# A change to a kernel

A Trainium2 kernel in Tile for eight cores. Each change is traced through the code before it is run; then its result is given, and at the end why.

## The inputs

From the reference program:

~~~python
D_MODEL = 1024
BATCH = 1
SEQ = 1024
DEPTH = 2
MIX_WIDTH = D_MODEL
POOL_WIDTH = D_MODEL // 4
SG_WIDTH = D_MODEL // 4
SB_WIDTH = D_MODEL // 2
POOL_WINDOWS = (2, 4, 8, 16)
N_POOL_GROUPS = len(POOL_WINDOWS)
POOL_GW = POOL_WIDTH // N_POOL_GROUPS
CHUNK = 128
SG_HEADS = 4
SG_HD = SG_WIDTH // SG_HEADS
SB_HD = 64
SB_HEADS = SB_WIDTH // SB_HD
Q_BLOCK = 128
IN_COLS = POOL_WIDTH + 2 * SG_WIDTH + 3 * SB_WIDTH
D_FF = 4 * D_MODEL
EPS = 1e-6
kernel_name = "hybrid_pool_sgmlp_stickbreak_block"
_drawn_inputs = setup_float32
def setup_float32(seed: int = 0) -> dict:
    key = jax.random.key(0)
    ks = jax.random.split(key, 16)
    f32 = jnp.float32
    nrm = lambda k, shape, s: jax.random.normal(k, shape, f32) * s
    return {
        "x": jax.random.normal(ks[0], (BATCH, SEQ, D_MODEL), f32),
        "norm1": 1.0 + nrm(ks[1], (DEPTH, D_MODEL), 0.02),
        "w_in": nrm(ks[2], (DEPTH, D_MODEL, IN_COLS), D_MODEL ** -0.5),
        "pool_w": nrm(ks[3], (DEPTH, N_POOL_GROUPS, POOL_GW, POOL_GW), POOL_GW ** -0.5),
        "pool_scale": 1.0 + nrm(ks[4], (DEPTH, POOL_WIDTH), 0.02),
        "sg_norm": 1.0 + nrm(ks[5], (DEPTH, SG_WIDTH), 0.02),
        "sg_w": nrm(ks[6], (DEPTH, SG_HEADS, CHUNK, CHUNK), 0.5 * CHUNK ** -0.5),
        "sg_b": 1.0 + nrm(ks[7], (DEPTH, SG_HEADS, CHUNK), 0.1),
        "w_out": nrm(ks[8], (DEPTH, MIX_WIDTH, D_MODEL), MIX_WIDTH ** -0.5),
        "norm2": 1.0 + nrm(ks[9], (DEPTH, D_MODEL), 0.02),
        "w_up": nrm(ks[10], (DEPTH, D_MODEL, D_FF), D_MODEL ** -0.5),
        "w_down": nrm(ks[11], (DEPTH, D_FF, D_MODEL), 0.5 * D_FF ** -0.5),
        "final_norm": 1.0 + nrm(ks[12], (D_MODEL,), 0.02),
    }
def setup_float32(seed=0):
    import zlib
    import numpy as np
    out = dict(_drawn_inputs(seed))
    spreads = {}
    factors = {'norm1': 3.154, 'pool_scale': 6.15, 'sg_norm': 8.0, 'norm2': 4.087, 'final_norm': 2.892}
    for name, (base, spread) in spreads.items():
        noise = np.random.default_rng([zlib.crc32(name.encode()), seed]).standard_normal(out[name].shape)
        drawn = base * np.exp(spread * noise) if base else spread * noise
        out[name] = __import__('jax').numpy.asarray(drawn.astype(out[name].dtype))
    for name, factor in factors.items():
        out[name] = (out[name] * factor).astype(out[name].dtype)
    return out
def setup_inputs():
    return {k: jnp.asarray(v).astype(jnp.bfloat16) for k, v in setup_float32(0).items()}
~~~

## The kernel

This version passes the check below.

~~~python
import numpy as np
import ml_dtypes
import concourse.bass as bass
from concourse import mybir
from concourse.masks import make_identity
from contextlib import ExitStack
A = mybir.ActivationFunctionType
O = mybir.AluOpType
BF = mybir.dt.bfloat16
F32 = mybir.dt.float32
I32 = mybir.dt.int32
G = [list(range(8))]
D = 1024
EPS = 1e-6
POOL_W = (2, 4, 8, 16)
RSQRT_MAGIC = 0x5F3759DF
def input_shard_spec():
    c = ("core_a", "core_b", "hbm")
    return {
        "w_up": (None, None, c),
        "w_down": (None, c, None),
        "sg_w": (None, None, "hbm", None),
        "sg_b": (None, None, "hbm"),
    }
def _tables():
    tab = np.zeros((8, 128, 516), np.float32)
    s = np.concatenate([np.arange(64), np.arange(-32, 0)])[:, None]
    t = np.arange(64)[None, :]
    for c in range(8):
        for h in range(2):
            for i, w in enumerate(POOL_W):
                cnt = np.minimum(t + 64 * c + 512 * h + 1, w)
                tab[c, 0:96, 256 * h + 64 * i:256 * h + 64 * i + 64] = ((t - s >= 0) & (t - s < w)) / cnt - (t == s)
        tab[c, :, 512] = c % 2
        tab[c, :, 513] = 1 - c % 2
        tab[c, :, 514] = (np.arange(128) // 64) == c % 2
    return tab.astype(ml_dtypes.bfloat16).reshape(8 * 128, 516)
def kernel(tc, ins, outs):
    nc = tc.nc
    out = outs[0]
    tab_d = nc.inline_tensor(_tables(), name="tab")
    pid = nc.sync.partition_id()
    gpid = nc.gpsimd.partition_id()
    with ExitStack() as st:
        cst = st.enter_context(tc.sbuf_pool(name="cst", bufs=1))
        wp = st.enter_context(tc.sbuf_pool(name="wp", bufs=1))
        sb = st.enter_context(tc.sbuf_pool(name="sb", bufs=2))
        at = st.enter_context(tc.sbuf_pool(name="at", bufs=3))
        pp = st.enter_context(tc.psum_pool(name="pp", bufs=1))
        banks = {"f": 2, "z": 2, "t": 1, "s": 3}
        def ps(tag, dtype=F32):
            n = 512 if dtype == F32 else 1024
            return pp.tile([128, n], dtype, tag=tag, name="ps_" + tag, bufs=banks[tag])
        x0 = sb.tile([128, D], BF, name="x0", tag="fo", bufs=1)
        for h in range(2):
            nc.sync.dma_start(out=x0[64 * h:64 * h + 64, :], in_=ins["x"][0][bass.ds(pid * 64 + 512 * h, 64), :])
        vecs = cst.tile([44, 128], BF, name="vecs")
        r0 = 0
        for nm, n in (("norm1", 16), ("norm2", 16), ("pool_scale", 4)):
            nc.scalar.dma_start(out=vecs[r0:r0 + n, :], in_=ins[nm][:, :].flatten().rearrange("(k p) -> k p", p=128))
            r0 += n
        nc.scalar.dma_start(out=vecs[36:44, :], in_=ins["final_norm"][:].rearrange("(k p) -> k p", p=128))
        SYNC = mybir.DependencyInfo(mybir.DependencyClass.Sync, mybir.DependencyReason.DATA)
        W = [{}, {}]
        PARTS = {"q": ("w_in", ((768, 512),), 2), "k": ("w_in", ((1280, 512),), 2), "v": ("w_in", ((1792, 512),), 2),
                 "va": ("w_in", ((512, 256), (0, 256)), 4), "u": ("w_in", ((256, 256),), 4),
                 "o": ("w_out", ((0, 1024),), 1), "up": ("w_up", ((0, 512),), 2), "dn": ("w_down", ((0, 1024),), 1)}
        def load(l, nm, dep=None):
            src, parts, step = PARTS[nm]
            s = ins[src][l].rearrange("(k p) c -> p k c", p=128)
            kk = s.shape[1]
            t = wp.tile([128, kk, sum(n for _, n in parts)], BF, name="w" + nm)
            o = 0
            for c0, n in parts:
                for k0 in range(0, kk, step):
                    d = nc.sync.dma_start(out=t[:, k0:k0 + step, o:o + n], in_=s[:, k0:k0 + step, c0:c0 + n])
                    if last[0] is not None:
                        tc.add_manual_dep(d.ins, last[0].ins.name, SYNC)
                    if (c0, k0 + step) == (parts[-1][0], kk):
                        W[l][nm] = t
                    yield
                o += n
        def loads(l, names):
            for nm in names:
                yield from load(l, nm)
        gsg, pw, sgb, raws = [], [], [], []
        def small_loads(l):
            t = cst.tile([64, 256], BF, name=f"gsg{l}")
            nc.sync.dma_start(out=t[:], in_=ins["sg_norm"][l:l + 1, :].broadcast_to([64, 256]))
            gsg.append(t)
            t = cst.tile([128, 2, 128], BF, name=f"pw{l}")
            nc.gpsimd.memset(t[:], 0.0)
            for e in range(2):
                nc.sync.dma_start(out=t[64 * e:64 * e + 64, :, 64 * e:64 * e + 64],
                                    in_=ins["pool_w"][l].rearrange("(j e) c d -> e c j d", e=2)[e])
            pw.append(t)
            t = cst.tile([128, 2, 64], BF, name=f"sgb{l}")
            for e in range(2):
                nc.sync.dma_start(out=t[64 * e:64 * e + 64, :, :],
                                    in_=ins["sg_b"][l].rearrange("(j e) t -> e j t", e=2)[e].unsqueeze(0).broadcast_to([64, 2, 64]))
            sgb.append(t)
            raw = cst.tile([64, 4, 128], BF, name=f"sgw{l}")
            nc.sync.dma_start(out=raw[:], in_=ins["sg_w"][l].rearrange("h t s -> t h s"))
            raws.append(raw)
        last = [None]
        for _ in loads(0, ("q", "k", "v")):
            pass
        tab = cst.tile([128, 516], BF, name="tab_s")
        nc.sync.dma_start(out=tab[:], in_=tab_d[bass.ds(pid * 128, 128), :])
        small_loads(0)
        for _ in loads(0, ("va", "u")):
            pass
        small_loads(1)
        ident = cst.tile([128, 128], BF, name="ident")
        make_identity(nc, ident[:])
        dmask = cst.tile([128, 128], BF, name="dmask")
        nc.gpsimd.memset(dmask[:], 0.0)
        nc.gpsimd.affine_select(out=dmask[:], in_=dmask[:], compare_op=O.is_ge, fill=-30000.0,
                                base=-1, pattern=[[-1, 128]], channel_multiplier=1)
        zeros = cst.tile([128, 1], BF, name="zeros")
        nc.gpsimd.memset(zeros[:], 0.0)
        onesD = cst.tile([128, 128], BF, name="onesD")
        nc.vector.memset(onesD[:], 1.0 / D)
        ones = cst.tile([64, 128], F32, name="ones")
        nc.vector.memset(ones[:], 1.0)
        identf = cst.tile([64, 64], F32, name="identf")
        nc.vector.tensor_copy(identf[:], ident[0:64, 0:64])
        mhalf = cst.tile([128, 1], F32, name="mhalf")
        nc.vector.memset(mhalf[:], -0.5)
        mone = cst.tile([64, 1], F32, name="mone")
        nc.vector.memset(mone[:], -1.0)
        xT = [cst.tile([128, 8, 64], F32, name=f"xT{h}") for h in range(2)]
        p = ps("t", BF)
        for k in range(8):
            nc.tensor.transpose(p[:, 128 * k:128 * k + 128], x0[:, 128 * k:128 * k + 128], ident[:])
        for h in range(2):
            nc.vector.tensor_copy(xT[h][:], p[:].rearrange("p (k t) -> p k t", k=8)[:, :, 64 * h:64 * h + 64])
        p = ps("s", BF)
        nc.tensor.transpose(p[:, 0:44], vecs[:], ident[0:44, 0:44])
        vT = cst.tile([128, 44], F32, name="vT")
        nc.vector.tensor_copy(vT[:], p[:, 0:44])
        g1 = [vT[:, 8 * l:8 * l + 8] for l in range(2)]
        g2 = [vT[:, 16 + 8 * l:24 + 8 * l] for l in range(2)]
        psc = [vT[:, 32 + 2 * l:34 + 2 * l] for l in range(2)]
        gf = vT[:, 36:44]
        sgT = []
        par = cst.tile([128, 4], F32, name="par")
        nc.vector.tensor_copy(par[:], tab[:, 512:516])
        warm = cst.tile([1, 1], F32, name="warm")
        nc.scalar.activation(out=warm[:], in_=mone[0:1, :], func=A.Sigmoid)
        def small_params(l):
            raw = raws[l]
            cat = cst.tile([64, 4, 128], BF, name=f"sgc{l}", tag="sgc")
            tmp = sb.tile([64, 4, 64], BF, name="sgx", tag="zn", bufs=1)
            nc.vector.tensor_scalar(out=tmp[:], in0=raw[:, :, 0:64], scalar1=par[0:64, 1:2], scalar2=None, op0=O.mult)
            nc.vector.scalar_tensor_tensor(out=cat[:, :, 0:64], in0=raw[:, :, 64:128], scalar=par[0:64, 0:1], in1=tmp[:],
                                           op0=O.mult, op1=O.add)
            nc.vector.tensor_scalar(out=cat[:, :, 64:128], in0=raw[:, :, 0:64], scalar1=par[0:64, 0:1], scalar2=None, op0=O.mult)
            nc.gpsimd.affine_select(out=cat[:, :, 0:64], in_=cat[:, :, 0:64], compare_op=O.is_ge, fill=0.0, base=0,
                                    pattern=[[0, 4], [-1, 64]], channel_multiplier=1)
            yield 0, 3.0, SIDE
            p = ps("s", BF)
            for h in range(4):
                nc.tensor.transpose(p[:, 64 * h:64 * h + 64], cat[:, h, :], ident[0:64, 0:64])
            t = cst.tile([128, 4, 64], BF, name=f"sgT{l}")
            nc.vector.tensor_copy(t[:].rearrange("p a b -> p (a b)"), p[:, 0:256])
            sgT.append(t)
            yield 0.2, 0, SIDE
        S = {}
        CHAIN, SIDE, FILL = 0, 1, 2
        def mm(*args, **kw):
            last[0] = nc.tensor.matmul(*args, **kw)
        def bc(ap, n):
            return ap.unsqueeze(2).broadcast_to([128, 8, n])
        def pre(H, g, nm):
            xg = sb.tile([128, 8, 64], BF, name="xg" + nm)
            nc.vector.tensor_tensor(out=xg[:], in0=xT[H][:], in1=bc(g, 64), op=O.mult)
            sq = sb.tile([128, 8, 64], BF, name="sq")
            nc.scalar.activation(out=sq[:], in_=xT[H][:], func=A.Square)
            return xg, sq
        def stats(sq, expo, nm):
            p = ps("s")
            for k in range(8):
                mm(p[0:64, 0:1], lhsT=sq[:, k, :], rhs=onesD[:, 0:1], start=(k == 0), stop=(k == 7))
            m = sb.tile([64, 1], F32, name="ms")
            nc.vector.tensor_scalar(out=m[:], in0=p[0:64, 0:1], scalar1=EPS, scalar2=None, op0=O.add)
            c = sb.tile([64, 1], F32, name="col" + nm)
            nc.gpsimd.tensor_tensor(out=c[:], in0=m[:], in1=expo[0:64, :], op=O.pow)
            dg = sb.tile([64, 64], F32, name="dg")
            nc.gpsimd.tensor_scalar(out=dg[:], in0=identf[:], scalar1=c[:], scalar2=None, op0=O.mult)
            return c, dg
        def spread(dg, nm):
            p = ps("s")
            mm(p[:, 0:64], lhsT=ones[:], rhs=dg[:], start=True, stop=True)
            r = sb.tile([128, 64], F32, name="row" + nm)
            nc.scalar.copy(r[:], p[:, 0:64])
            return r
        def L1(l, H):
            w = W[l]
            while "v" not in w:
                yield 0, 0.3, CHAIN
            hT, sq = pre(H, g1[l], "1")
            yield 0, 0.7, CHAIN
            rc, dg = stats(sq, mhalf, "1")
            src = sb.tile([64, 3, 8, 64], BF, name="src")
            p1 = ps("s")
            for c, nm in enumerate("qk"):
                for j in range(4):
                    for k in range(8):
                        mm(p1[:, 256 * c + 64 * j:256 * c + 64 * j + 64], lhsT=w[nm][:, k, 128 * j:128 * j + 128], rhs=hT[:, k, :],
                           start=(k == 0), stop=(k == 7))
            r = spread(dg, "1")
            p2 = ps("s")
            for j in range(4):
                for k in range(8):
                    mm(p2[:, 64 * j:64 * j + 64], lhsT=w["v"][:, k, 128 * j:128 * j + 128], rhs=hT[:, k, :],
                       start=(k == 0), stop=(k == 7))
            for p, c0, n in ((p1, 0, 2), (p2, 2, 1)):
                for e in range(2):
                    dst = src[:, c0:c0 + n].rearrange("p c (j e) t -> p (c j) e t", e=2)[:, :, e, :]
                    nc.vector.tensor_tensor(out=dst, in0=p[64 * e:64 * e + 64, 0:256 * n].rearrange("p (a t) -> p a t", t=64),
                                            in1=r[64 * e:64 * e + 64, :].unsqueeze(1).broadcast_to([64, 4 * n, 64]), op=O.mult)
            qkv = sb.tile([64, 3, 8, 64], BF, name=f"qkv{H}", bufs=2 - H)
            with tc.collective(replica_groups=G, shared_outs=[qkv[:]], sems=1, stream=f"s{H}") as cc:
                n = cc.remote_dma_broadcast_einops(qkv[:], src[:], remote_sem=cc.sems[0], rearrange="R p c S f -> S p c R f")
                cc.wait_inc(cc.sems[0], n, acquire=[qkv[:]])
            S["qkv", l, H] = qkv
            streams.append(Stream(gate(l, H, hT, r, rc), SIDE, now[0], H))
            yield 3.5, 4.5, CHAIN
        def gelu(t, shape, nm):
            C3 = 0.044715
            a = sb.tile(shape, F32, name="ga" + nm, bufs=1)
            nc.scalar.activation(out=a[:], in_=t[:], func=A.Square)
            nc.gpsimd.tensor_scalar(out=a[:], in0=a[:], scalar1=C3, scalar2=1.0, op0=O.mult, op1=O.add)
            nc.gpsimd.tensor_tensor(out=a[:], in0=a[:], in1=t[:], op=O.mult)
            nc.scalar.activation(out=a[:], in_=a[:], func=A.Sigmoid, scale=2 * (2 / np.pi) ** 0.5)
            z = sb.tile(shape, F32, name="gz" + nm)
            nc.gpsimd.tensor_tensor(out=z[:], in0=a[:], in1=t[:], op=O.mult)
            return z
        def gate(l, H, hT, r, rc):
            w = W[l]
            while "u" not in w:
                yield 0, 0.5, SIDE
            p = ps("s")
            for k in range(8):
                mm(p[0:64, :], lhsT=hT[:, k, :], rhs=w["va"][:, k, :], start=(k == 0), stop=(k == 7))
            zn = sb.tile([64, 256], F32, name="zn", bufs=1)
            nc.scalar.mul(zn[:], p[0:64, 0:256], rc[:])
            acat = sb.tile([96, 256], BF, name="acat")
            vs = sb.tile([96, 256], BF, name="vs")
            nc.scalar.mul(acat[0:64, :], p[0:64, 256:512], rc[:])
            nc.scalar.mul(vs[64:96, :], p[32:64, 256:512], rc[32:64, :])
            pu = ps("s")
            for j in range(2):
                for k in range(8):
                    mm(pu[:, 64 * j:64 * j + 64], lhsT=w["u"][:, k, 128 * j:128 * j + 128], rhs=hT[:, k, :],
                       start=(k == 0), stop=(k == 7))
            un = sb.tile([128, 2, 64], F32, name="un", bufs=1)
            nc.vector.tensor_tensor(out=un[:], in0=pu[:, 0:128].rearrange("p (j t) -> p j t", j=2),
                                    in1=r[:].unsqueeze(1).broadcast_to([128, 2, 64]), op=O.mult)
            zv = gelu(zn, [64, 256], "v")
            uT = gelu(un, [128, 2, 64], "u")
            yield 3.0, 2.0, SIDE
            ms = sb.tile([64, 1], F32, name="msg")
            jk = sb.tile([64, 256], BF, name="jk", bufs=1)
            nc.vector.tensor_tensor_reduce(out=jk[:], in0=zv[:], in1=zv[:], scale=1.0 / 256, scalar=EPS,
                                           op0=O.mult, op1=O.add, accum_out=ms[:])
            rg = sb.tile([64, 1], F32, name="rsg")
            nc.gpsimd.tensor_tensor(out=rg[:], in0=ms[:], in1=mhalf[0:64, :], op=O.pow)
            yield 0, 1.0, SIDE
            nc.vector.scalar_tensor_tensor(out=vs[0:64, :], in0=zv[:], scalar=rg[:], in1=gsg[l][:], op0=O.mult, op1=O.mult)
            vcat = sb.tile([128, 256], BF, name="vcat")
            nc.gpsimd.tensor_copy(vcat[0:64, :], vs[0:64, :])
            hv = sb.tile([96, 9, 256], BF, name="hv")
            if H == 0:
                nc.gpsimd.memset(hv[:, 0, :], 0.0)
            else:
                while ("hl", l) not in S:
                    yield 0, 0.5, SIDE
                nc.gpsimd.tensor_copy(hv[64:96, 0, :], S["hl", l][64:96, :])
                nc.gpsimd.memset(hv[0:64, 0, :], 0.0)
            with tc.collective(replica_groups=G, shared_outs=[hv[:]], sems=1, stream=f"g{H}") as cc:
                n = cc.remote_dma_broadcast_einops(hv[:, 1:9, :], vs[:], remote_sem=cc.sems[0], repeat="R p f -> S p R f")
                cc.wait_inc(cc.sems[0], n, acquire=[hv[:, 1:9, :]])
            yield 0, 5.0, SIDE
            nc.gpsimd.tensor_copy(vcat[64:128, :], hv[0:64, bass.ds(gpid, 1), :].rearrange("p a f -> p (a f)"))
            nc.gpsimd.tensor_copy(acat[64:96, :], hv[64:96, bass.ds(gpid, 1), :].rearrange("p a f -> p (a f)"))
            if H == 0:
                S["hl", l] = sb.tile([96, 256], BF, name="hl", bufs=1)
                nc.gpsimd.tensor_copy(S["hl", l][64:96, :], hv[64:96, 8, :])
            yield 0, 0.8, SIDE
            yT = sb.tile([128, 4, 64], BF, name="yT")
            p = ps("s")
            for g in range(4):
                mm(p[64 * (g % 2):64 * (g % 2) + 64, 64 * (g // 2):64 * (g // 2) + 64],
                   lhsT=acat[:, 64 * g:64 * g + 64], rhs=tab[0:96, 256 * H + 64 * g:256 * H + 64 * g + 64],
                   start=True, stop=True)
            dT = sb.tile([128, 2, 64], BF, name="dT")
            nc.scalar.copy(dT[:].rearrange("p a b -> p (a b)"), p[:, 0:128])
            p = ps("s")
            for h in range(4):
                mm(p[64 * (h % 2):64 * (h % 2) + 64, 64 * (h // 2):64 * (h // 2) + 64],
                   lhsT=vcat[:, 64 * h:64 * h + 64], rhs=sgT[l][:, h, :], start=True, stop=True)
            sv = sb.tile([128, 2, 64], F32, name="sv", bufs=1)
            nc.vector.tensor_tensor(out=sv[:], in0=p[:, 0:128].rearrange("p (j t) -> p j t", j=2), in1=sgb[l][:], op=O.add)
            nc.gpsimd.tensor_tensor(out=yT[:, 2:4, :], in0=sv[:], in1=uT[:], op=O.mult)
            yield 0.6, 0.6, SIDE
            p = ps("s")
            for j in range(2):
                mm(p[:, 64 * j:64 * j + 64], lhsT=pw[l][:, j, :], rhs=dT[:, j, :], start=True, stop=True)
            for j in range(2):
                nc.scalar.mul(yT[:, j, :], p[:, 64 * j:64 * j + 64], psc[l][:, j:j + 1])
            S["yT", l, H] = yT
            yield 0.1, 0, SIDE
        def AT(l, H):
            while ("vg", l, 0) not in S and H == 1:
                yield 0, 0.5, CHAIN
            qkv = S["qkv", l, H]
            p = ps("t", BF)
            for b in range(4):
                nc.tensor.transpose(p[:, 64 * b:64 * b + 64], qkv[:, 2, 2 * b:2 * b + 2, :].rearrange("p a b -> p (a b)"), ident[0:64, 0:64])
            vg = sb.tile([128, 4, 2, 64], BF, name=f"vg{H}", bufs=2 - H)
            S["vg", l, H] = vg
            ys = sb.tile([128, 8, 64], BF, name="ys")
            st_ = {}
            def s1(i):
                m = at.tile([128, D + 1], F32, name="m")
                q = qkv[:, 0, 2 * (i % 4):2 * (i % 4) + 2, :].rearrange("p a b -> p (a b)")
                for hh in range(H, -1, -1):
                    w_ = 512 if hh < H else 128 * (i % 4 + 1)
                    p = ps("z")
                    mm(p[:, 0:w_], lhsT=q, rhs=S["qkv", l, hh][:, 1, 0:w_ // 64, :].rearrange("p a b -> p (a b)"),
                       start=True, stop=(hh < H))
                    if hh == H:
                        mm(p[:, w_ - 128:w_], lhsT=ident[:], rhs=dmask[:], start=False, stop=True)
                    nc.scalar.activation(out=m[:, 512 * hh:512 * hh + w_], in_=p[:, 0:w_], func=A.Sigmoid, scale=-0.125)
                st_[i] = m
            def s2(i):
                n = (i + 1) * 128
                m = st_[i]
                P = m
                nc.gpsimd.memset(P[:, n:n + 1], 1.0)
                nc.vector.tensor_tensor_scan(out=P[:, 0:n][:, ::-1], data0=m[:, 0:n][:, ::-1], data1=zeros[:].broadcast_to([128, n]),
                                             initial=1.0, op0=O.mult, op1=O.add)
                a = at.tile([128, D], BF, name="a")
                c = 5 * n // 8
                nc.gpsimd.tensor_tensor(out=a[:, 0:c], in0=P[:, 1:c + 1], in1=P[:, 0:c], op=O.subtract)
                nc.vector.tensor_tensor(out=a[:, c:n], in0=P[:, c + 1:n + 1], in1=P[:, c:n], op=O.subtract)
                st_[i] = a
            def s3(i):
                n = (i + 1) * 128
                a = st_[i]
                p = ps("t", BF)
                for kb in range(i + 1):
                    nc.tensor.transpose(p[:, 128 * kb:128 * kb + 128], a[:, 128 * kb:128 * kb + 128], ident[:])
                aT = at.tile([128, D], BF, name="aT")
                nc.scalar.copy(aT[:, 0:n], p[:, 0:n])
                st_[i] = aT
            def s4(i):
                aT = st_[i]
                p = ps("s")
                for kb in range(i + 1):
                    mm(p[:, 0:128], lhsT=S["vg", l, kb // 4][:, kb % 4].rearrange("p a b -> p (a b)"),
                       rhs=aT[:, 128 * kb:128 * kb + 128], start=(kb == 0), stop=(kb == i))
                j = i % 4
                nc.scalar.mul(ys[:, 2 * j:2 * j + 2, :].rearrange("p a b -> p (a b)"), p[:, 0:128], par[:, 2:3])
            blocks = [4 * H + j for j in (3, 2, 1, 0)]
            for step in range(7):
                pe = 0.2
                if step < 4:
                    s1(blocks[step])
                    pe += 0.4 * (1 + H)
                if step == 0:
                    nc.scalar.copy(vg[:], p[:, 0:256].rearrange("p (b t) -> p b t", b=4).unsqueeze(2).broadcast_to([128, 4, 2, 64]))
                if step < 4:
                    s2(blocks[step])
                if 3 <= step:
                    s4(blocks[step - 3])
                    pe += 0.4
                if 2 <= step < 6:
                    s3(blocks[step - 2])
                    pe += 0.5
                if step < 6:
                    yield pe, (1.0, 2.0)[H] if step < 5 else 1.0, CHAIN
            yg = sb.tile([128, 8, 64], BF, name="yg")
            with tc.collective(replica_groups=G, shared_outs=[yg[:]], sems=1, stream=f"s{H}") as cc:
                n = cc.remote_dma_broadcast_einops(yg[:], ys[:], remote_sem=cc.sems[0], rearrange="R p S f -> S p R f")
                cc.wait_inc(cc.sems[0], n, acquire=[yg[:]])
            S["yg", l, H] = yg
            yield 0.5, 3.5, CHAIN
        def L2(l, H):
            while ("yT", l, H) not in S or "o" not in W[l]:
                yield 0, 0.3, CHAIN
            w, yT, yg = W[l], S["yT", l, H], S["yg", l, H]
            yp = sb.tile([128, 4, 64], BF, name="yp")
            v = yg[:].rearrange("p (j e) t -> p j e t", e=2)
            nc.vector.tensor_tensor(out=yp[:], in0=v[:, :, 0, :], in1=v[:, :, 1, :], op=O.add)
            p = ps("s")
            for b in range(8):
                for j in range(8):
                    rhs = yT[:, j, :] if j < 4 else yp[:, j - 4, :]
                    mm(p[:, 64 * b:64 * b + 64], lhsT=w["o"][:, j, 128 * b:128 * b + 128], rhs=rhs,
                       start=(j == 0), stop=(j == 7))
            nc.vector.tensor_tensor(out=xT[H][:], in0=xT[H][:], in1=p[:].rearrange("p (b t) -> p b t", b=8), op=O.add)
            h2, sq = pre(H, g2[l], "2")
            hg = sb.tile([128, 8, 8, 64], BF, name="hg", tag=f"hg{H}", bufs=1)
            with tc.collective(replica_groups=G, shared_outs=[hg[:]], sems=1, stream=f"s{H}") as cc:
                n = cc.remote_dma_broadcast_einops(hg[:].rearrange("p r k t -> p r (k t)"), h2[:].rearrange("p k t -> p (k t)"),
                                                   remote_sem=cc.sems[0], repeat="R p f -> S p R f")
                cc.wait_inc(cc.sems[0], n, acquire=[hg[:]])
            yield 2.1, 1.6, CHAIN
            _, dg = stats(sq, mone, "2")
            S["dg", H] = dg
            yield 0.3, 3.0, FILL
            r2 = spread(S["dg", H], "2")
            w = W[l]
            while ("ff", l, 0) not in S and H == 1 or "dn" not in w:
                yield 0, 0.5, FILL
            act = sb.tile([128, 4, 512], BF, name="act")
            for m in range(4):
                p = ps("f")
                for k in range(8):
                    mm(p[:].rearrange("p (r t) -> p r t", r=8), lhsT=w["up"][:, k, 128 * m:128 * m + 128],
                       rhs=hg[:, :, k, :], start=(k == 0), stop=(k == 7))
                rl = at.tile([128, 512], BF, name="rl", bufs=2)
                nc.scalar.activation(out=rl[:], in_=p[:], func=A.Relu)
                nc.vector.tensor_tensor(out=act[:, m, :], in0=rl[:], in1=rl[:], op=O.mult)
                yield 2.1, 0 if m < 3 else 0.9, FILL
            fr = []
            for c in range(2):
                f_ = sb.tile([128, 8, 4, 64], BF, name=f"fs{c}", tag="fs", bufs=3)
                for b in range(4):
                    p = ps("f")
                    for k in range(4):
                        mm(p[:], lhsT=w["dn"][:, k, 512 * c + 128 * b:512 * c + 128 * b + 128], rhs=act[:, k, :],
                           start=(k == 0), stop=(k == 3))
                    eng = nc.scalar.copy if b % 2 else nc.vector.tensor_copy
                    eng(f_[:, :, b, :], p[:].rearrange("p (r t) -> p r t", r=8))
                    if b < 3:
                        yield 1.05, 0, FILL
                t = sb.tile([128, 8, 256], BF, name=f"fr{c}", bufs=1)
                with tc.collective(replica_groups=G, shared_outs=[t[:]], sems=1, stream=f"s{H}") as cc:
                    n = cc.remote_dma_broadcast_einops(t[:], f_[:].rearrange("p s b t -> p s (b t)"),
                                                       remote_sem=cc.sems[0], rearrange="R p S f -> S p R f")
                    cc.wait_inc(cc.sems[0], n, acquire=[t[:]])
                fr.append(t)
                if c == 0:
                    yield 1.05, 0, FILL
            S["ff", l, H] = True
            yield 1.05, 0, CHAIN
            for c in range(2):
                p = ps("s")
                for q in range(8):
                    mm(p[:, 0:256], lhsT=ident[:], rhs=fr[c][:, q, :], start=(q == 0), stop=(q == 7))
                x_ = xT[H][:, 4 * c:4 * c + 4, :]
                d = sb.tile([128, 4, 64], F32, name="d", bufs=1)
                nc.vector.tensor_tensor(out=d[:], in0=p[:, 0:256].rearrange("p (b t) -> p b t", b=4),
                                        in1=r2[:].unsqueeze(1).broadcast_to([128, 4, 64]), op=O.mult)
                nc.vector.tensor_tensor(out=x_, in0=x_, in1=d[:], op=O.add)
                yield 1.05, (2.5, 0.8)[c], CHAIN
        def FIN(H):
            xg, sq = pre(H, gf, "1")
            yield 0, 0.7, CHAIN
            rc, _ = stats(sq, mhalf, "1")
            p = ps("t", BF)
            for k in range(8):
                nc.tensor.transpose(p[0:64, 128 * k:128 * k + 128], xg[:, k, :], ident[:])
            yield 0.8, 1.0, CHAIN
            fo = sb.tile([64, D], BF, name="fo", tag="fo", bufs=1)
            nc.vector.tensor_scalar(out=fo[:, 0:512], in0=p[0:64, 0:512], scalar1=rc[:], scalar2=None, op0=O.mult)
            nc.scalar.mul(fo[:, 512:1024], p[0:64, 512:1024], rc[:])
            cols = ((0, 512), (512, 256), (768, 256))
            fg = [sb.tile([64, 8, 512], BF, name="fg0", tag=f"hg{H}", bufs=1)]
            fg += [at.tile([64, 8, 256], BF, name=f"fg{c}", tag="m") for c in (1, 2)]
            for t, (c0, n) in zip(fg, cols):
                with tc.collective(replica_groups=G, shared_outs=[t[:]], sems=1, stream=f"s{H}") as cc:
                    i = cc.remote_dma_broadcast_einops(t[:], fo[:, c0:c0 + n], remote_sem=cc.sems[0], repeat="R p f -> S p R f")
                    cc.wait_inc(cc.sems[0], i, acquire=[t[:]])
                nc.sync.dma_start(out=out[0][512 * H:512 * H + 512, c0:c0 + n].rearrange("(r p) f -> p r f", p=64), in_=t[:])
            yield 0, 0, CHAIN
        class Stream:
            def __init__(self, gen, cls, ready, H):
                self.gen, self.cls, self.ready, self.H = gen, cls, ready, H
        now = [0.0]
        streams = []
        queue = []
        def chain(H):
            for l in range(2):
                yield from L1(l, H)
                if (l, H) == (0, 0):
                    queue.append(loads(0, ("o", "up", "dn")))
                if (l, H) == (0, 1):
                    queue.append(loads(1, ("q", "k", "v", "va", "u", "o")))
                yield from AT(l, H)
                yield from L2(l, H)
                if (l, H) == (0, 1):
                    queue.append(loads(1, ("up", "dn")))
            yield from FIN(H)
        with tc.manual_schedule(engines={mybir.EngineType.PE, mybir.EngineType.Activation, mybir.EngineType.DVE}):
            streams += [Stream(chain(0), CHAIN, 0.0, 0), Stream(chain(1), CHAIN, 3.0, 1)]
            loaded = 0.0
            streams += [Stream(small_params(0), SIDE, 9.0, 0), Stream(small_params(1), SIDE, 40.0, 0)]
            while streams:
                ready = [s for s in streams if s.ready <= now[0] + 0.05]
                if not ready:
                    now[0] = min(s.ready for s in streams)
                    continue
                s = min(ready, key=lambda s: (s.cls, s.H, s.ready))
                try:
                    fr_=s.gen
                    while getattr(fr_,'gi_yieldfrom',None) is not None: fr_=fr_.gi_yieldfrom
                    lc=fr_.gi_frame.f_locals
                    print('STG|%s %s %s L%s|'%(fr_.__name__,lc.get('l','-'),lc.get('H','-'),fr_.gi_frame.f_lineno)+nc.get_next_instruction_name(),'@%.1f'%now[0],flush=True)
                    pe, lat, s.cls = next(s.gen)
                    now[0] += pe
                    s.ready = now[0] + lat
                except StopIteration:
                    streams.remove(s)
                while queue and loaded <= now[0]:
                    try:
                        next(queue[0])
                        loaded = max(loaded, now[0] - 2.0) + 0.9
                    except StopIteration:
                        queue.pop(0)
~~~

## The check

Each version is built for the chip and then run in the instruction-level simulator with its race detector on. The run must end, and the outputs must be finite and agree with the reference within bounds. A version can fail by a data race, a semaphore race, a deadlock, NaN or inf, wrong values, a read of memory that it has not written, or a refusal by the build. The simulator fills memory that was never written with NaN and refuses most reads of bytes that still belong to an earlier tile. Tile gives a tile its slot at its first write; tiles of one tag take their slots in the order in which the code first writes them, while other ready work may be reordered; a deadlock over slots is found when the kernel is built.

## Change 1, to the kernel above

~~~diff
--- before.py
+++ after.py
@@ -151,7 +151,7 @@
         def small_params(l):
             raw = raws[l]
             cat = cst.tile([64, 4, 128], BF, name=f"sgc{l}", tag="sgc")
-            tmp = sb.tile([64, 4, 64], BF, name="sgx", tag="zn", bufs=1)
+            tmp = sb.tile([64, 4, 64], BF, name="sgx", tag="jk", bufs=1)
             nc.vector.tensor_scalar(out=tmp[:], in0=raw[:, :, 0:64], scalar1=par[0:64, 1:2], scalar2=None, op0=O.mult)
             nc.vector.scalar_tensor_tensor(out=cat[:, :, 0:64], in0=raw[:, :, 64:128], scalar=par[0:64, 0:1], in1=tmp[:],
                                            op0=O.mult, op1=O.add)
@@ -168,6 +168,13 @@
             yield 0.2, 0, SIDE
         S = {}
         CHAIN, SIDE, FILL = 0, 1, 2
+        free = {"s": 2, "m": 3, "a": 2, "aT": 2, "fr0": 1, "fr1": 1, "gate": 1}
+        def take(nm, cls, n=1):
+            while free[nm] < n:
+                yield 0, 0.1, cls
+            free[nm] -= n
+        def give(nm, n=1):
+            free[nm] += n
         def mm(*args, **kw):
             last[0] = nc.tensor.matmul(*args, **kw)
         def bc(ap, n):
@@ -202,48 +209,48 @@
             hT, sq = pre(H, g1[l], "1")
             yield 0, 0.7, CHAIN
             rc, dg = stats(sq, mhalf, "1")
+            yield 0.2, 0, CHAIN
             src = sb.tile([64, 3, 8, 64], BF, name="src")
-            p1 = ps("s")
-            for c, nm in enumerate("qk"):
+            def proj(p, o, nm):
                 for j in range(4):
                     for k in range(8):
-                        mm(p1[:, 256 * c + 64 * j:256 * c + 64 * j + 64], lhsT=w[nm][:, k, 128 * j:128 * j + 128], rhs=hT[:, k, :],
+                        mm(p[:, o + 64 * j:o + 64 * j + 64], lhsT=w[nm][:, k, 128 * j:128 * j + 128], rhs=hT[:, k, :],
                            start=(k == 0), stop=(k == 7))
-            r = spread(dg, "1")
-            p2 = ps("s")
-            for j in range(4):
-                for k in range(8):
-                    mm(p2[:, 64 * j:64 * j + 64], lhsT=w["v"][:, k, 128 * j:128 * j + 128], rhs=hT[:, k, :],
-                       start=(k == 0), stop=(k == 7))
-            for p, c0, n in ((p1, 0, 2), (p2, 2, 1)):
+            def put(p, c0, n):
                 for e in range(2):
                     dst = src[:, c0:c0 + n].rearrange("p c (j e) t -> p (c j) e t", e=2)[:, :, e, :]
                     nc.vector.tensor_tensor(out=dst, in0=p[64 * e:64 * e + 64, 0:256 * n].rearrange("p (a t) -> p a t", t=64),
                                             in1=r[64 * e:64 * e + 64, :].unsqueeze(1).broadcast_to([64, 4 * n, 64]), op=O.mult)
+            yield from take("s", CHAIN)
+            p1 = ps("s")
+            proj(p1, 0, "q")
+            yield 1.05, 0, CHAIN
+            proj(p1, 256, "k")
+            r = spread(dg, "1")
+            yield 1.15, 0, CHAIN
+            put(p1, 0, 2)
+            p2 = ps("s")
+            proj(p2, 0, "v")
+            yield 1.05, 0, CHAIN
+            put(p2, 2, 1)
+            give("s")
             qkv = sb.tile([64, 3, 8, 64], BF, name=f"qkv{H}", bufs=2 - H)
             with tc.collective(replica_groups=G, shared_outs=[qkv[:]], sems=1, stream=f"s{H}") as cc:
                 n = cc.remote_dma_broadcast_einops(qkv[:], src[:], remote_sem=cc.sems[0], rearrange="R p c S f -> S p c R f")
                 cc.wait_inc(cc.sems[0], n, acquire=[qkv[:]])
             S["qkv", l, H] = qkv
             streams.append(Stream(gate(l, H, hT, r, rc), SIDE, now[0], H))
-            yield 3.5, 4.5, CHAIN
-        def gelu(t, shape, nm):
-            C3 = 0.044715
-            a = sb.tile(shape, F32, name="ga" + nm, bufs=1)
-            nc.scalar.activation(out=a[:], in_=t[:], func=A.Square)
-            nc.gpsimd.tensor_scalar(out=a[:], in0=a[:], scalar1=C3, scalar2=1.0, op0=O.mult, op1=O.add)
-            nc.gpsimd.tensor_tensor(out=a[:], in0=a[:], in1=t[:], op=O.mult)
-            nc.scalar.activation(out=a[:], in_=a[:], func=A.Sigmoid, scale=2 * (2 / np.pi) ** 0.5)
-            z = sb.tile(shape, F32, name="gz" + nm)
-            nc.gpsimd.tensor_tensor(out=z[:], in0=a[:], in1=t[:], op=O.mult)
-            return z
+            yield 0, 4.0, CHAIN
         def gate(l, H, hT, r, rc):
             w = W[l]
             while "u" not in w:
                 yield 0, 0.5, SIDE
+            yield from take("gate", SIDE)
+            yield from take("s", SIDE)
             p = ps("s")
             for k in range(8):
                 mm(p[0:64, :], lhsT=hT[:, k, :], rhs=w["va"][:, k, :], start=(k == 0), stop=(k == 7))
+            yield 2.1, 0, SIDE
             zn = sb.tile([64, 256], F32, name="zn", bufs=1)
             nc.scalar.mul(zn[:], p[0:64, 0:256], rc[:])
             acat = sb.tile([96, 256], BF, name="acat")
@@ -255,12 +262,32 @@
                 for k in range(8):
                     mm(pu[:, 64 * j:64 * j + 64], lhsT=w["u"][:, k, 128 * j:128 * j + 128], rhs=hT[:, k, :],
                        start=(k == 0), stop=(k == 7))
+            yield 0.5, 0, SIDE
             un = sb.tile([128, 2, 64], F32, name="un", bufs=1)
             nc.vector.tensor_tensor(out=un[:], in0=pu[:, 0:128].rearrange("p (j t) -> p j t", j=2),
                                     in1=r[:].unsqueeze(1).broadcast_to([128, 2, 64]), op=O.mult)
-            zv = gelu(zn, [64, 256], "v")
-            uT = gelu(un, [128, 2, 64], "u")
-            yield 3.0, 2.0, SIDE
+            give("s")
+            yield 0, 0.4, SIDE
+            gz = []
+            pairs = ((zn, [64, 256], "v"), (un, [128, 2, 64], "u"))
+            for t, shape, nm in pairs:
+                a = sb.tile(shape, F32, name="ga" + nm, bufs=1)
+                nc.scalar.activation(out=a[:], in_=t[:], func=A.Square)
+                nc.gpsimd.tensor_scalar(out=a[:], in0=a[:], scalar1=0.044715, scalar2=1.0, op0=O.mult, op1=O.add)
+                nc.gpsimd.tensor_tensor(out=a[:], in0=a[:], in1=t[:], op=O.mult)
+                gz.append(a)
+                if nm == "v":
+                    yield 0, 0.8, SIDE
+            yield 0, 1.0, SIDE
+            zs = []
+            for (t, shape, nm), a in zip(pairs, gz):
+                nc.scalar.activation(out=a[:], in_=a[:], func=A.Sigmoid, scale=2 * (2 / np.pi) ** 0.5)
+                z = sb.tile(shape, F32, name="gz" + nm)
+                nc.gpsimd.tensor_tensor(out=z[:], in0=a[:], in1=t[:], op=O.mult)
+                zs.append(z)
+            zv, uT = zs
+            give("gate")
+            yield 0, 1.3, SIDE
             ms = sb.tile([64, 1], F32, name="msg")
             jk = sb.tile([64, 256], BF, name="jk", bufs=1)
             nc.vector.tensor_tensor_reduce(out=jk[:], in0=zv[:], in1=zv[:], scale=1.0 / 256, scalar=EPS,
@@ -316,15 +343,13 @@
             while ("vg", l, 0) not in S and H == 1:
                 yield 0, 0.5, CHAIN
             qkv = S["qkv", l, H]
-            p = ps("t", BF)
-            for b in range(4):
-                nc.tensor.transpose(p[:, 64 * b:64 * b + 64], qkv[:, 2, 2 * b:2 * b + 2, :].rearrange("p a b -> p (a b)"), ident[0:64, 0:64])
-            vg = sb.tile([128, 4, 2, 64], BF, name=f"vg{H}", bufs=2 - H)
-            S["vg", l, H] = vg
             ys = sb.tile([128, 8, 64], BF, name="ys")
-            st_ = {}
-            def s1(i):
+            done = []
+            def block(i):
+                n = (i + 1) * 128
+                yield from take("m", CHAIN)
                 m = at.tile([128, D + 1], F32, name="m")
+                nc.gpsimd.memset(m[:, n:n + 1], 1.0)
                 q = qkv[:, 0, 2 * (i % 4):2 * (i % 4) + 2, :].rearrange("p a b -> p (a b)")
                 for hh in range(H, -1, -1):
                     w_ = 512 if hh < H else 128 * (i % 4 + 1)
@@ -334,54 +359,46 @@
                     if hh == H:
                         mm(p[:, w_ - 128:w_], lhsT=ident[:], rhs=dmask[:], start=False, stop=True)
                     nc.scalar.activation(out=m[:, 512 * hh:512 * hh + w_], in_=p[:, 0:w_], func=A.Sigmoid, scale=-0.125)
-                st_[i] = m
-            def s2(i):
-                n = (i + 1) * 128
-                m = st_[i]
-                P = m
-                nc.gpsimd.memset(P[:, n:n + 1], 1.0)
-                nc.vector.tensor_tensor_scan(out=P[:, 0:n][:, ::-1], data0=m[:, 0:n][:, ::-1], data1=zeros[:].broadcast_to([128, n]),
+                yield n / 1900, 0.4 + 0.4 * H, CHAIN
+                nc.vector.tensor_tensor_scan(out=m[:, 0:n][:, ::-1], data0=m[:, 0:n][:, ::-1], data1=zeros[:].broadcast_to([128, n]),
                                              initial=1.0, op0=O.mult, op1=O.add)
-                a = at.tile([128, D], BF, name="a")
+                yield from take("a", CHAIN)
+                a = at.tile([128, D], BF, name="a", bufs=2)
                 c = 5 * n // 8
-                nc.gpsimd.tensor_tensor(out=a[:, 0:c], in0=P[:, 1:c + 1], in1=P[:, 0:c], op=O.subtract)
-                nc.vector.tensor_tensor(out=a[:, c:n], in0=P[:, c + 1:n + 1], in1=P[:, c:n], op=O.subtract)
-                st_[i] = a
-            def s3(i):
-                n = (i + 1) * 128
-                a = st_[i]
+                nc.gpsimd.tensor_tensor(out=a[:, 0:c], in0=m[:, 1:c + 1], in1=m[:, 0:c], op=O.subtract)
+                nc.vector.tensor_tensor(out=a[:, c:n], in0=m[:, c + 1:n + 1], in1=m[:, c:n], op=O.subtract)
+                give("m")
+                yield 0, 0.6 + n * 0.0035, CHAIN
+                yield from take("aT", CHAIN)
                 p = ps("t", BF)
                 for kb in range(i + 1):
                     nc.tensor.transpose(p[:, 128 * kb:128 * kb + 128], a[:, 128 * kb:128 * kb + 128], ident[:])
                 aT = at.tile([128, D], BF, name="aT")
                 nc.scalar.copy(aT[:, 0:n], p[:, 0:n])
-                st_[i] = aT
-            def s4(i):
-                aT = st_[i]
+                give("a")
+                yield n / 1700, 0.2 + n / 1100, CHAIN
                 p = ps("s")
                 for kb in range(i + 1):
                     mm(p[:, 0:128], lhsT=S["vg", l, kb // 4][:, kb % 4].rearrange("p a b -> p (a b)"),
                        rhs=aT[:, 128 * kb:128 * kb + 128], start=(kb == 0), stop=(kb == i))
                 j = i % 4
                 nc.scalar.mul(ys[:, 2 * j:2 * j + 2, :].rearrange("p a b -> p (a b)"), p[:, 0:128], par[:, 2:3])
-            blocks = [4 * H + j for j in (3, 2, 1, 0)]
-            for step in range(7):
-                pe = 0.2
-                if step < 4:
-                    s1(blocks[step])
-                    pe += 0.4 * (1 + H)
-                if step == 0:
-                    nc.scalar.copy(vg[:], p[:, 0:256].rearrange("p (b t) -> p b t", b=4).unsqueeze(2).broadcast_to([128, 4, 2, 64]))
-                if step < 4:
-                    s2(blocks[step])
-                if 3 <= step:
-                    s4(blocks[step - 3])
-                    pe += 0.4
-                if 2 <= step < 6:
-                    s3(blocks[step - 2])
-                    pe += 0.5
-                if step < 6:
-                    yield pe, (1.0, 2.0)[H] if step < 5 else 1.0, CHAIN
+                give("aT")
+                done.append(i)
+                yield n / 1900, 0, CHAIN
+            t0 = now[0]
+            p = ps("t", BF)
+            for b in range(4):
+                nc.tensor.transpose(p[:, 64 * b:64 * b + 64], qkv[:, 2, 2 * b:2 * b + 2, :].rearrange("p a b -> p (a b)"), ident[0:64, 0:64])
+            vg = sb.tile([128, 4, 2, 64], BF, name=f"vg{H}", bufs=2 - H)
+            S["vg", l, H] = vg
+            nc.scalar.copy(vg[:], p[:, 0:256].rearrange("p (b t) -> p b t", b=4).unsqueeze(2).broadcast_to([128, 4, 2, 64]))
+            for j in (3, 2, 1, 0):
+                n = 128 * (4 * H + j + 1)
+                streams.append(Stream(block(4 * H + j), CHAIN, t0, H))
+                t0 += 0.3 + n * 0.0024
+            while len(done) < 4:
+                yield 0, 0.2, CHAIN
             yg = sb.tile([128, 8, 64], BF, name="yg")
             with tc.collective(replica_groups=G, shared_outs=[yg[:]], sems=1, stream=f"s{H}") as cc:
                 n = cc.remote_dma_broadcast_einops(yg[:], ys[:], remote_sem=cc.sems[0], rearrange="R p S f -> S p R f")
@@ -395,23 +412,26 @@
             yp = sb.tile([128, 4, 64], BF, name="yp")
             v = yg[:].rearrange("p (j e) t -> p j e t", e=2)
             nc.vector.tensor_tensor(out=yp[:], in0=v[:, :, 0, :], in1=v[:, :, 1, :], op=O.add)
+            yield from take("s", CHAIN)
             p = ps("s")
             for b in range(8):
                 for j in range(8):
                     rhs = yT[:, j, :] if j < 4 else yp[:, j - 4, :]
                     mm(p[:, 64 * b:64 * b + 64], lhsT=w["o"][:, j, 128 * b:128 * b + 128], rhs=rhs,
                        start=(j == 0), stop=(j == 7))
+            yield 2.1, 0, CHAIN
             nc.vector.tensor_tensor(out=xT[H][:], in0=xT[H][:], in1=p[:].rearrange("p (b t) -> p b t", b=8), op=O.add)
+            give("s")
             h2, sq = pre(H, g2[l], "2")
             hg = sb.tile([128, 8, 8, 64], BF, name="hg", tag=f"hg{H}", bufs=1)
             with tc.collective(replica_groups=G, shared_outs=[hg[:]], sems=1, stream=f"s{H}") as cc:
                 n = cc.remote_dma_broadcast_einops(hg[:].rearrange("p r k t -> p r (k t)"), h2[:].rearrange("p k t -> p (k t)"),
                                                    remote_sem=cc.sems[0], repeat="R p f -> S p R f")
                 cc.wait_inc(cc.sems[0], n, acquire=[hg[:]])
-            yield 2.1, 1.6, CHAIN
+            yield 0, 2.0, CHAIN
             _, dg = stats(sq, mone, "2")
             S["dg", H] = dg
-            yield 0.3, 3.0, FILL
+            yield 0.1, 3.0, FILL
             r2 = spread(S["dg", H], "2")
             w = W[l]
             while ("ff", l, 0) not in S and H == 1 or "dn" not in w:
@@ -422,10 +442,11 @@
                 for k in range(8):
                     mm(p[:].rearrange("p (r t) -> p r t", r=8), lhsT=w["up"][:, k, 128 * m:128 * m + 128],
                        rhs=hg[:, :, k, :], start=(k == 0), stop=(k == 7))
+                yield 2.1, 0, CHAIN
                 rl = at.tile([128, 512], BF, name="rl", bufs=2)
                 nc.scalar.activation(out=rl[:], in_=p[:], func=A.Relu)
                 nc.vector.tensor_tensor(out=act[:, m, :], in0=rl[:], in1=rl[:], op=O.mult)
-                yield 2.1, 0 if m < 3 else 0.9, FILL
+                yield 0, 0 if m < 3 else 0.8, FILL
             fr = []
             for c in range(2):
                 f_ = sb.tile([128, 8, 4, 64], BF, name=f"fs{c}", tag="fs", bufs=3)
@@ -434,10 +455,12 @@
                     for k in range(4):
                         mm(p[:], lhsT=w["dn"][:, k, 512 * c + 128 * b:512 * c + 128 * b + 128], rhs=act[:, k, :],
                            start=(k == 0), stop=(k == 3))
+                    yield 1.05, 0, CHAIN
                     eng = nc.scalar.copy if b % 2 else nc.vector.tensor_copy
                     eng(f_[:, :, b, :], p[:].rearrange("p (r t) -> p r t", r=8))
                     if b < 3:
-                        yield 1.05, 0, FILL
+                        yield 0, 0, FILL
+                yield from take(f"fr{c}", FILL)
                 t = sb.tile([128, 8, 256], BF, name=f"fr{c}", bufs=1)
                 with tc.collective(replica_groups=G, shared_outs=[t[:]], sems=1, stream=f"s{H}") as cc:
                     n = cc.remote_dma_broadcast_einops(t[:], f_[:].rearrange("p s b t -> p s (b t)"),
@@ -445,27 +468,32 @@
                     cc.wait_inc(cc.sems[0], n, acquire=[t[:]])
                 fr.append(t)
                 if c == 0:
-                    yield 1.05, 0, FILL
+                    yield 0, 0, FILL
             S["ff", l, H] = True
-            yield 1.05, 0, CHAIN
+            yield 0, 0, CHAIN
             for c in range(2):
+                yield from take("s", CHAIN)
                 p = ps("s")
                 for q in range(8):
                     mm(p[:, 0:256], lhsT=ident[:], rhs=fr[c][:, q, :], start=(q == 0), stop=(q == 7))
+                give(f"fr{c}")
+                yield 1.05, 0, CHAIN
                 x_ = xT[H][:, 4 * c:4 * c + 4, :]
                 d = sb.tile([128, 4, 64], F32, name="d", bufs=1)
                 nc.vector.tensor_tensor(out=d[:], in0=p[:, 0:256].rearrange("p (b t) -> p b t", b=4),
                                         in1=r2[:].unsqueeze(1).broadcast_to([128, 4, 64]), op=O.mult)
                 nc.vector.tensor_tensor(out=x_, in0=x_, in1=d[:], op=O.add)
-                yield 1.05, (2.5, 0.8)[c], CHAIN
+                give("s")
+                yield 0, (2.5, 0.8)[c], CHAIN
         def FIN(H):
             xg, sq = pre(H, gf, "1")
             yield 0, 0.7, CHAIN
             rc, _ = stats(sq, mhalf, "1")
+            yield 0.2, 0.8, CHAIN
             p = ps("t", BF)
             for k in range(8):
                 nc.tensor.transpose(p[0:64, 128 * k:128 * k + 128], xg[:, k, :], ident[:])
-            yield 0.8, 1.0, CHAIN
+            yield from take("m", CHAIN, 2)
             fo = sb.tile([64, D], BF, name="fo", tag="fo", bufs=1)
             nc.vector.tensor_scalar(out=fo[:, 0:512], in0=p[0:64, 0:512], scalar1=rc[:], scalar2=None, op0=O.mult)
             nc.scalar.mul(fo[:, 512:1024], p[0:64, 512:1024], rc[:])
@@ -477,6 +505,7 @@
                     i = cc.remote_dma_broadcast_einops(t[:], fo[:, c0:c0 + n], remote_sem=cc.sems[0], repeat="R p f -> S p R f")
                     cc.wait_inc(cc.sems[0], i, acquire=[t[:]])
                 nc.sync.dma_start(out=out[0][512 * H:512 * H + 512, c0:c0 + n].rearrange("(r p) f -> p r f", p=64), in_=t[:])
+            give("m", 2)
             yield 0, 0, CHAIN
         class Stream:
             def __init__(self, gen, cls, ready, H):
~~~

### Trace

1. The hunks, in order.
   - `sgx` moves from tag `zn` to tag `jk`.
   - Counters `free`, `take` and `give` appear, Python-side only.
   - L1 is cut into segments around p1 and p2 (bank tag `s`).
   - `gelu` is unrolled into gate, with yields and a `gate` token.
   - s1 to s4 of AT become four `block` streams on `z`, `t`, `s`, `m`, `a`, `aT`; `a` drops to 2 slots.
   - L2 gets `take("s")`, yields while an `f` or `s` bank is held, and `fr0`/`fr1` tokens.
   - FIN takes two `m` while holding a `t` bank.

2. Ground rule. PE, ACT and DVE run in emission order under `manual_schedule`. A cycle therefore needs an instruction that waits on a slot whose last reader is emitted later. The test for each tag is whether the tiles held across a yield, plus one tile used within a segment, fit its slots.

3. Bank `s`, 3 slots, `free["s"]` = 2. Holders across yields are L1 (p1, then p2), gate (p, then pu), L2 (p) and the fold (p), each behind `take`. In L1, `put(p1, 0, 2)` is emitted before p2's first matmul, so one token covers both. In gate, all three `nc.scalar.mul` reads of p precede pu. Transient users (`stats`, `spread`, the last matmuls of a block, the later half of gate, `small_params`) write and read with no yield between. With two tokens out, the third bank serves them and frees in the same segment. Two held plus one is three, so this fits.

4. Bank `f`, 2 slots. p is now held over `yield 2.1, 0, CHAIN`, one per chain. H=1 starts only once `("ff", l, 0)` is in S. H=0 of layer 1 needs W[1]["dn"], queued only after L2(0,1). Even one per chain makes two.

5. Bank `z`, 2 slots: matmul and Sigmoid share a segment. For i=7, hh=1 has w_=512 and hh=0 has 512; both are read at once.

6. Tags `m`, `a`, `aT`. Does a block ever use an `m` column unwritten? For i=7, n=1024, the memset writes column 1024 and Sigmoid writes 0:1024. For i=5, n=768, hh=1 has w_=256, reaching 512+256=768, and the memset writes 768. For i=0, n=128, the memset writes 128. The subtract reads 1:c+1 and c+1:n+1, all written. `give("m")` follows the last read, `give("a")` follows the transposes, and `give("aT")` follows the matmuls. A block waits for `a` while holding `m`, and for `aT` while holding `a`. It waits for nothing while holding `aT`, so the token order has no cycle. Slots are 3, 2 and 3 against tokens 3, 2 and 2.

7. Does a block read `vg` or `ys` too early? `nc.scalar.copy(vg[:]...` is emitted before the streams are appended. H=1 waits for `("vg", l, 0)`. The yg collective follows `while len(done) < 4`, so all four `ys` slices are written before the send.

8. Bank `t`, 1 slot. In `block` and AT, transposes and copy share a segment. FIN differs: the transposes fill p, then `yield from take("m", CHAIN, 2)` can yield before `fo` reads p. Were a block to emit its `t` transposes then, PE would wait for p's release. The block's ACT copy would wait on PE and stand ahead of `nc.scalar.mul(fo[:, 512:1024]...` on ACT: a cycle. Can FIN(0) meet a block of AT(1,1)?

9. Running the clock from the end of L2(0,1):
   - `loads(1, ("up", "dn"))` needs 4+4 pieces at 0.9, about 7. Only then can FF(1,0) start.
   - FF(1,0) costs 4×2.1 + 8×1.05 = 16.8 of PE, with many pieces entering as FILL behind CHAIN work.
   - The folds add 2.1 + 3.3. FIN(0) comes at about 7+17+5 = 29 at the earliest, and later once L1(1,1) and the blocks take PE time.
   - L1(1,1) costs about 4.2 of PE and stats plus latency, so AT(1,1) starts near 8.5. Its blocks start 0, 2.8, 5.2 and 7.4 later, and the last (n=640) runs about 5.5. It ends near 22, perhaps 25 with contention.

   So the blocks are over when FIN(0) asks, and `free["m"]` is 3. A block also holds `m` only about n/1900+0.8, 1.3 at most unless delayed or waiting for `a`, so two held at once would be unusual. FIN(1) follows FIN(0), whose `give("m", 2)` is in the segment of its own tiles. The margin is an estimate, not a proof.

10. Gate tags. `zn`, `un`, `gav` and `gau` have one slot and are now held across yields. The `gate` token is taken before the first write and given after the last `z` multiply, so two gates never overlap there. `sgx` in `zn` would have sat outside that token. In `jk` (512 B, as large as `jk` itself) its writer and DVE reader are in one segment, and the `jk` reduce is one instruction.

11. Two-slot tags held across yields, among them: `dg`, `sq`, `xg1`, `row1`, `col1`, `acat`, `vs`, `vcat`, `hv`, `dT`. Each chain holds one `dg`, even across the FILL wait and the new L1 yields. L2(l,H) waits for yT, so gate(0,H) is over before L1(1,H); at most two gates live at once.

12. `fr0`, `fr1`, one slot each: H=1's take waits until H=0's fold has emitted its reads, and that fold needs nothing from H=1. Polling with `yield 0, 0.1` puts the stream beyond the 0.05 window, so the loop advances.

13. Python names. `r` in `put` is bound before the first call. `n` in `block` is its own. `sgT[0]` is appended about 3 after `small_params(0)` first runs (ready at 9.0). The gate passes its 5.0 and 0.8 latencies after the hv send before indexing it, and the older `ready` goes first among SIDE streams of H=0. `gsg` and `sgb` are filled beforehand.

14. Accumulation. q groups and k groups in p1 each run start to stop in order, in disjoint columns, and `put` reads after the k groups. The arithmetic is otherwise unchanged, and operands keep their engines and memories. SBUF falls by one `a` slot, 2048 B.

15. Weighing. The only cycle found is conditional: FIN's `t` bank across a take that would have to wait. The clock puts AT(1,1) several units before FIN(0), so `while free[nm] < n:` should fall through. All other holders fit their slots. The forecast is a pass, with deadlock at FIN as the main remaining risk.

Verdict before the run: it passes the check (chance of passing: 77 in 100).

### Result

The version passed the check.

## Why change 1 passed

A near version deadlocked:

~~~text
concourse.bass_interp.DeadlockException: Deadlock detected!
Tile sgx_568 (needed by I-569, InstTensorScalarPtr from kernel.py::155) is waiting for a slot of tag 'zn' of pool 'sb' (bufs=1); all of that tag's slots are held by zn_536.
Tile m_773 (needed by I-774, InstMemset from kernel.py::342) is waiting for a slot of tag 'm' (without tag= or offset=, a tile's tag is its name) of pool 'at' (bufs=3); all of that tag's slots are held by m_590, m_597, m_693.
Tile ps_s_663 (needed by I-664, InstMatmult from kernel.py::172) is waiting for a slot of tag 's' of pool 'pp' (bufs=3); all of that tag's slots are held by ps_s_542, ps_s_577, ps_s_642.
[cut]
~~~

From that version to this one (the hunks that bear on the fault; 9 others are left out):

~~~diff
--- before.py
+++ after.py
@@ -152,5 +152,5 @@
             raw = raws[l]
             cat = cst.tile([64, 4, 128], BF, name=f"sgc{l}", tag="sgc")
-            tmp = sb.tile([64, 4, 64], BF, name="sgx", tag="zn", bufs=1)
+            tmp = sb.tile([64, 4, 64], BF, name="sgx", tag="jk", bufs=1)
             nc.vector.tensor_scalar(out=tmp[:], in0=raw[:, :, 0:64], scalar1=par[0:64, 1:2], scalar2=None, op0=O.mult)
             nc.vector.scalar_tensor_tensor(out=cat[:, :, 0:64], in0=raw[:, :, 64:128], scalar=par[0:64, 0:1], in1=tmp[:],
@@ -169,4 +169,11 @@
         S = {}
         CHAIN, SIDE, FILL = 0, 1, 2
+        free = {"s": 2, "m": 3, "a": 2, "aT": 2, "fr0": 1, "fr1": 1, "gate": 1}
+        def take(nm, cls, n=1):
+            while free[nm] < n:
+                yield 0, 0.1, cls
+            free[nm] -= n
+        def give(nm, n=1):
+            free[nm] += n
         def mm(*args, **kw):
             last[0] = nc.tensor.matmul(*args, **kw)
@@ -215,5 +222,6 @@
                     nc.vector.tensor_tensor(out=dst, in0=p[64 * e:64 * e + 64, 0:256 * n].rearrange("p (a t) -> p a t", t=64),
                                             in1=r[64 * e:64 * e + 64, :].unsqueeze(1).broadcast_to([64, 4 * n, 64]), op=O.mult)
-            p1, p2 = ps("s"), ps("s")
+            yield from take("s", CHAIN)
+            p1 = ps("s")
             proj(p1, 0, "q")
             yield 1.05, 0, CHAIN
@@ -222,7 +230,9 @@
             yield 1.15, 0, CHAIN
             put(p1, 0, 2)
+            p2 = ps("s")
             proj(p2, 0, "v")
             yield 1.05, 0, CHAIN
             put(p2, 2, 1)
+            give("s")
             qkv = sb.tile([64, 3, 8, 64], BF, name=f"qkv{H}", bufs=2 - H)
             with tc.collective(replica_groups=G, shared_outs=[qkv[:]], sems=1, stream=f"s{H}") as cc:
@@ -236,4 +246,6 @@
             while "u" not in w:
                 yield 0, 0.5, SIDE
+            yield from take("gate", SIDE)
+            yield from take("s", SIDE)
             p = ps("s")
             for k in range(8):
@@ -255,4 +267,5 @@
             nc.vector.tensor_tensor(out=un[:], in0=pu[:, 0:128].rearrange("p (j t) -> p j t", j=2),
                                     in1=r[:].unsqueeze(1).broadcast_to([128, 2, 64]), op=O.mult)
+            give("s")
             yield 0, 0.4, SIDE
             gz = []
@@ -274,4 +287,5 @@
                 zs.append(z)
             zv, uT = zs
+            give("gate")
             yield 0, 1.3, SIDE
             ms = sb.tile([64, 1], F32, name="msg")
@@ -330,13 +344,9 @@
                 yield 0, 0.5, CHAIN
             qkv = S["qkv", l, H]
-            p = ps("t", BF)
-            for b in range(4):
-                nc.tensor.transpose(p[:, 64 * b:64 * b + 64], qkv[:, 2, 2 * b:2 * b + 2, :].rearrange("p a b -> p (a b)"), ident[0:64, 0:64])
-            vg = sb.tile([128, 4, 2, 64], BF, name=f"vg{H}", bufs=2 - H)
-            S["vg", l, H] = vg
             ys = sb.tile([128, 8, 64], BF, name="ys")
             done = []
             def block(i):
                 n = (i + 1) * 128
+                yield from take("m", CHAIN)
                 m = at.tile([128, D + 1], F32, name="m")
                 nc.gpsimd.memset(m[:, n:n + 1], 1.0)
@@ -353,9 +363,12 @@
                 nc.vector.tensor_tensor_scan(out=m[:, 0:n][:, ::-1], data0=m[:, 0:n][:, ::-1], data1=zeros[:].broadcast_to([128, n]),
                                              initial=1.0, op0=O.mult, op1=O.add)
-                a = at.tile([128, D], BF, name="a")
+                yield from take("a", CHAIN)
+                a = at.tile([128, D], BF, name="a", bufs=2)
                 c = 5 * n // 8
                 nc.gpsimd.tensor_tensor(out=a[:, 0:c], in0=m[:, 1:c + 1], in1=m[:, 0:c], op=O.subtract)
                 nc.vector.tensor_tensor(out=a[:, c:n], in0=m[:, c + 1:n + 1], in1=m[:, c:n], op=O.subtract)
+                give("m")
                 yield 0, 0.6 + n * 0.0035, CHAIN
+                yield from take("aT", CHAIN)
                 p = ps("t", BF)
                 for kb in range(i + 1):
~~~

The easiest place to break is a tile kept across a `yield`. PE, ACT and DVE run in emission order, so a wait for a slot never ends when, for all of that tag's slots, the last read stands behind the waiting instruction on the same engine, or depends on work that does. That rule rests on the code's `manual_schedule` and the message.

Three things guard it here. `free = {"s": 2, "m": 3, ...}` keeps held tiles within their slots: two `s` tokens leave a third bank for `stats` and `spread`. `take` polls before the first write of a held tile, so that write is emitted only after the reads that free its slot have been emitted. `tag="jk"` moves `sgx` out of `zn`, whose tile gate now holds across yields.

The near version lacked all three. `sgx_568`, written by DVE at I-569, waited for `zn_536`. DVE therefore never reached its later work: likely the `un` read that frees `ps_s_542`, and the scans and subtracts after which the `m` tiles are free. `m_773` found `m_590, m_597, m_693` in all three slots, and `ps_s_663` found all three banks held. The message is cut, so the closing ACT link is only likely: the Sigmoid of gate's `ga` tile, which the last multiply that reads `zn` needs, queued behind gate's Square of `un`, which needs the DVE write of `un` behind I-569.

In the kernel before the change, `zn` was written and fully read with no yield between. The near version's build gave no program, so no chip was reached.

The trace in hindsight. The forecast was right. Steps 3, 6 and 10 decide it: they cover the three tags that the printed part of the near version's message names, `s`, `m` and `zn`.

Step 12, in "that fold needs nothing from H=1", leaves out that the fold does `yield from take("s", CHAIN)`; one of the two tokens may be held by H=1's L1, L2 or gate, though not while H=1 waits in its own take of `fr0` or `fr1`. Its conclusion stands, because a stream holding `s` takes no further token before `give("s")`; gate takes `gate` first.

Step 9's clock (16.8 of PE, about 29 against 22) and step 13's order of `sgT` are estimates. The pass settles both for this build: FIN's held `t` bank closed no cycle, and `sgT` was filled in time.

To carry over. When yields are put between a tile's write and its last read under a manual engine order, count per tag the tiles held plus the transient ones against its slots, and look for any other stream sharing that tag outside the guard, as `sgx` did in `zn`.
